# S5 phase: PSUM slot assignment of the late input projections and the operator flip, with one weight conversion and one projection issued earlier

A Trainium2 kernel in Tile, reviewed for correctness before it was run.

## The reference

~~~python
import math
import jax, jax.numpy as jnp
from jax import lax
import numpy as np
D_MODEL = 1024
BATCH = 1
SEQ = 512
DEPTH = 2
DEC_BATCH = 8
DEC_SEQ = 8
PAST_LEN = 4096
PAGE_SIZE = 128
N_META = 16
N_MIXERS = 2
N_LAYERS_A = (DEPTH + 1) // 2
N_LAYERS_B = DEPTH // 2
S5_WIDTH = D_MODEL
S5_GROUP = 16
S5_GROUPS = S5_WIDTH // S5_GROUP
S5_STATE = 64
RG_WIDTH = D_MODEL
RG_BLOCKS = 4
RG_BLOCK = RG_WIDTH // RG_BLOCKS
RG_CONV = 4
RG_C = 8.0
FF_WIDTH = 2816
FF_CONV = 3
DN_ALPHA = (2 * DEPTH) ** 0.25
DN_BETA = (8 * DEPTH) ** -0.25
LN_EPS = 1e-5
kernel_name = "s5_rglru_convffn_deepnorm_meta_step"
def layer_norm(x, g, b):
    xf = x.astype(jnp.float32)
    mu = jnp.mean(xf, -1, keepdims=True)
    var = jnp.mean(jnp.square(xf - mu), -1, keepdims=True)
    y = (xf - mu) * lax.rsqrt(var + LN_EPS) * g.astype(jnp.float32) + b.astype(jnp.float32)
    return y.astype(x.dtype)
def causal_dwconv(x, hist, w, b):
    K = w.shape[0]
    L = x.shape[1]
    xp = jnp.concatenate([hist.astype(x.dtype), x], axis=1)
    y = b + w[0] * xp[:, 0:L]
    for k in range(1, K):
        y = y + w[k] * xp[:, k:k + L]
    return y, xp[:, L:]
def _complex_combine(e1, e2):
    a1r, a1i, b1r, b1i = e1
    a2r, a2i, b2r, b2i = e2
    return (a1r * a2r - a1i * a2i,
            a1r * a2i + a1i * a2r,
            a2r * b1r - a2i * b1i + b2r,
            a2r * b1i + a2i * b1r + b2i)
def _real_combine(e1, e2):
    a1, b1 = e1
    a2, b2 = e2
    return a1 * a2, a2 * b1 + b2
def s5_mixer(x, h_re, h_im, w_in, lam_re, lam_im, log_step, b_re, b_im, c_re, c_im, d_skip, w_out):
    f32 = jnp.float32
    Bsz, L, _ = x.shape
    u = x @ w_in
    ug = u.astype(f32).reshape(Bsz, L, S5_GROUPS, S5_GROUP)
    step = jnp.exp(log_step.astype(f32))[:, None]
    lr, li = lam_re.astype(f32), lam_im.astype(f32)
    mag = jnp.exp(lr * step)
    ab_re, ab_im = mag * jnp.cos(li * step), mag * jnp.sin(li * step)
    den = lr * lr + li * li
    nr, ni = ab_re - 1.0, ab_im
    q_re = ((nr * lr + ni * li) / den)[..., None]
    q_im = ((ni * lr - nr * li) / den)[..., None]
    br, bi = b_re.astype(f32), b_im.astype(f32)
    bb_re = q_re * br - q_im * bi
    bb_im = q_re * bi + q_im * br
    bu_re = jnp.einsum('blgh,gph->blgp', ug, bb_re)
    bu_im = jnp.einsum('blgh,gph->blgp', ug, bb_im)
    hr, hi = h_re.astype(f32), h_im.astype(f32)
    bu_re = bu_re.at[:, 0].add(ab_re * hr - ab_im * hi)
    bu_im = bu_im.at[:, 0].add(ab_re * hi + ab_im * hr)
    a_re = jnp.broadcast_to(ab_re, bu_re.shape)
    a_im = jnp.broadcast_to(ab_im, bu_im.shape)
    _, _, s_re, s_im = lax.associative_scan(_complex_combine, (a_re, a_im, bu_re, bu_im), axis=1)
    y = (jnp.einsum('blgp,ghp->blgh', s_re, c_re.astype(f32))
         - jnp.einsum('blgp,ghp->blgh', s_im, c_im.astype(f32)))
    y = y.reshape(Bsz, L, S5_WIDTH) + d_skip.astype(f32) * u.astype(f32)
    gy = jax.nn.gelu(y).astype(x.dtype)
    vg = gy @ w_out
    out = vg[..., :D_MODEL] * jax.nn.sigmoid(vg[..., D_MODEL:])
    return out, s_re[:, -1], s_im[:, -1]
def rglru_mixer(x, h0, conv_hist, w_in, conv_w, conv_b, w_gates, b_gates, lam, w_out):
    f32 = jnp.float32
    Bsz, L, _ = x.shape
    z = x @ w_in
    gate = jax.nn.gelu(z[..., :RG_WIDTH])
    xc, new_hist = causal_dwconv(z[..., RG_WIDTH:], conv_hist, conv_w, conv_b)
    xg = xc.reshape(Bsz, L, RG_BLOCKS, RG_BLOCK)
    gts = jnp.einsum('blnc,ncd->blnd', xg, w_gates)
    r = jax.nn.sigmoid((gts[..., :RG_BLOCK].reshape(Bsz, L, RG_WIDTH) + b_gates[:RG_WIDTH]).astype(f32))
    i = jax.nn.sigmoid((gts[..., RG_BLOCK:].reshape(Bsz, L, RG_WIDTH) + b_gates[RG_WIDTH:]).astype(f32))
    log_a = -RG_C * r * jax.nn.softplus(-lam.astype(f32))
    a = jnp.exp(log_a)
    mult = jnp.sqrt(-jnp.expm1(2.0 * log_a))
    b = mult * (i * xc.astype(f32))
    b = b.at[:, 0].add(a[:, 0] * h0.astype(f32))
    _, h = lax.associative_scan(_real_combine, (a, b), axis=1)
    y = (h.astype(x.dtype) * gate) @ w_out
    return y, h[:, -1], new_hist
def conv_ffn(x, hist, w_up, conv_w, conv_b, w_down):
    up = x @ w_up
    upc, new_hist = causal_dwconv(up, hist, conv_w, conv_b)
    y = (jax.nn.gelu(upc[..., FF_WIDTH:]) * upc[..., :FF_WIDTH]) @ w_down
    return y, new_hist
def _trunk(h, s5_re0, s5_im0, rg_h0, rg_conv0, ff_conv0, p):
    s5r, s5i, rgh, rgc, ffc = [], [], [], [], []
    for i in range(DEPTH):
        j = i // N_MIXERS
        if i % N_MIXERS == 0:
            mix, sr, si = s5_mixer(h, s5_re0[j], s5_im0[j], p['s5_w_in'][j], p['s5_lam_re'][j],
                                   p['s5_lam_im'][j], p['s5_log_step'][j], p['s5_b_re'][j],
                                   p['s5_b_im'][j], p['s5_c_re'][j], p['s5_c_im'][j],
                                   p['s5_d'][j], p['s5_w_out'][j])
            s5r.append(sr)
            s5i.append(si)
        else:
            mix, hr, cb = rglru_mixer(h, rg_h0[j], rg_conv0[j], p['rg_w_in'][j], p['rg_conv_w'][j],
                                      p['rg_conv_b'][j], p['rg_w_gates'][j], p['rg_b_gates'][j],
                                      p['rg_lam'][j], p['rg_w_out'][j])
            rgh.append(hr)
            rgc.append(cb)
        h = layer_norm(DN_ALPHA * h + mix, p['ln_g'][i, 0], p['ln_b'][i, 0])
        f, fb = conv_ffn(h, ff_conv0[i], p['ffn_w_up'][i], p['ffn_conv_w'][i], p['ffn_conv_b'][i],
                         p['ffn_w_down'][i])
        ffc.append(fb)
        h = layer_norm(DN_ALPHA * h + f, p['ln_g'][i, 1], p['ln_b'][i, 1])
    return h, jnp.stack(s5r), jnp.stack(s5i), jnp.stack(rgh), jnp.stack(rgc), jnp.stack(ffc)
def setup_inputs(seed: int = 0) -> dict:
    key = jax.random.key(seed)
    ks = list(jax.random.split(key, 40))
    nrm = lambda k, s, sc: jax.random.normal(k, s, jnp.float32) * sc
    E, G, P, H = S5_WIDTH, S5_GROUPS, S5_STATE, S5_GROUP
    R, F = RG_WIDTH, FF_WIDTH
    lam_im = jnp.pi * jnp.arange(P, dtype=jnp.float32)
    a_c = jax.random.uniform(ks[20], (N_LAYERS_B, R), jnp.float32, 0.9, 0.999)
    s = a_c ** (1.0 / RG_C)
    s5_w_out = jnp.concatenate([nrm(ks[18], (N_LAYERS_A, E, D_MODEL), E ** -0.5 * DN_BETA),
                                nrm(ks[19], (N_LAYERS_A, E, D_MODEL), E ** -0.5)], axis=-1)
    return {
        "x_prompt": nrm(ks[0], (BATCH, SEQ, D_MODEL), 1.0),
        "x_sample": nrm(ks[1], (DEC_BATCH, DEC_SEQ, D_MODEL), 1.0),
        "state_s5_re": nrm(ks[2], (N_LAYERS_A, DEC_BATCH, G, P), 0.1),
        "state_s5_im": nrm(ks[3], (N_LAYERS_A, DEC_BATCH, G, P), 0.1),
        "state_rg_h": nrm(ks[4], (N_LAYERS_B, DEC_BATCH, R), 0.5),
        "state_rg_conv": nrm(ks[5], (N_LAYERS_B, DEC_BATCH, RG_CONV - 1, R), 1.0),
        "state_ffn_conv": nrm(ks[6], (DEPTH, DEC_BATCH, FF_CONV - 1, 2 * F), 1.0),
        "meta_tokens": nrm(ks[7], (N_META, D_MODEL), 1.0),
        "s5_w_in": nrm(ks[8], (N_LAYERS_A, D_MODEL, E), D_MODEL ** -0.5),
        "s5_lam_re": -0.5 + nrm(ks[9], (N_LAYERS_A, G, P), 0.01),
        "s5_lam_im": lam_im + nrm(ks[10], (N_LAYERS_A, G, P), 0.01),
        "s5_log_step": jax.random.uniform(ks[11], (N_LAYERS_A, G), jnp.float32,
                                          math.log(0.001), math.log(0.1)),
        "s5_b_re": nrm(ks[12], (N_LAYERS_A, G, P, H), (2 * H) ** -0.5),
        "s5_b_im": nrm(ks[13], (N_LAYERS_A, G, P, H), (2 * H) ** -0.5),
        "s5_c_re": nrm(ks[14], (N_LAYERS_A, G, H, P), 0.5),
        "s5_c_im": nrm(ks[15], (N_LAYERS_A, G, H, P), 0.5),
        "s5_d": nrm(ks[16], (N_LAYERS_A, E), 1.0),
        "s5_w_out": s5_w_out,
        "rg_w_in": nrm(ks[21], (N_LAYERS_B, D_MODEL, 2 * R), D_MODEL ** -0.5),
        "rg_conv_w": nrm(ks[22], (N_LAYERS_B, RG_CONV, R), RG_CONV ** -0.5),
        "rg_conv_b": nrm(ks[23], (N_LAYERS_B, R), 0.01),
        "rg_w_gates": nrm(ks[24], (N_LAYERS_B, RG_BLOCKS, RG_BLOCK, 2 * RG_BLOCK), RG_BLOCK ** -0.5),
        "rg_b_gates": nrm(ks[25], (N_LAYERS_B, 2 * R), 0.01),
        "rg_lam": jnp.log(s) - jnp.log1p(-s),
        "rg_w_out": nrm(ks[26], (N_LAYERS_B, R, D_MODEL), R ** -0.5 * DN_BETA),
        "ffn_w_up": nrm(ks[27], (DEPTH, D_MODEL, 2 * F), D_MODEL ** -0.5),
        "ffn_conv_w": nrm(ks[28], (DEPTH, FF_CONV, 2 * F), FF_CONV ** -0.5),
        "ffn_conv_b": nrm(ks[29], (DEPTH, 2 * F), 0.01),
        "ffn_w_down": nrm(ks[30], (DEPTH, F, D_MODEL), F ** -0.5 * DN_BETA),
        "ln_g": 1.0 + nrm(ks[31], (DEPTH, 2, D_MODEL), 0.02),
        "ln_b": nrm(ks[32], (DEPTH, 2, D_MODEL), 0.02),
    }
def reference(x_prompt, x_sample, state_s5_re, state_s5_im, state_rg_h, state_rg_conv, state_ffn_conv,
              meta_tokens, s5_w_in, s5_lam_re, s5_lam_im, s5_log_step, s5_b_re, s5_b_im, s5_c_re,
              s5_c_im, s5_d, s5_w_out, rg_w_in, rg_conv_w, rg_conv_b, rg_w_gates, rg_b_gates, rg_lam,
              rg_w_out, ffn_w_up, ffn_conv_w, ffn_conv_b, ffn_w_down, ln_g, ln_b):
    p = dict(s5_w_in=s5_w_in, s5_lam_re=s5_lam_re, s5_lam_im=s5_lam_im, s5_log_step=s5_log_step,
             s5_b_re=s5_b_re, s5_b_im=s5_b_im, s5_c_re=s5_c_re, s5_c_im=s5_c_im, s5_d=s5_d,
             s5_w_out=s5_w_out, rg_w_in=rg_w_in, rg_conv_w=rg_conv_w, rg_conv_b=rg_conv_b,
             rg_w_gates=rg_w_gates, rg_b_gates=rg_b_gates, rg_lam=rg_lam, rg_w_out=rg_w_out,
             ffn_w_up=ffn_w_up, ffn_conv_w=ffn_conv_w, ffn_conv_b=ffn_conv_b, ffn_w_down=ffn_w_down,
             ln_g=ln_g, ln_b=ln_b)
    bp = x_prompt.shape[0]
    dt = x_prompt.dtype
    h_p = jnp.concatenate([jnp.broadcast_to(meta_tokens[None].astype(dt), (bp, N_META, D_MODEL)),
                           x_prompt], axis=1)
    z_s5 = jnp.zeros((N_LAYERS_A, bp, S5_GROUPS, S5_STATE), jnp.float32)
    z_rgh = jnp.zeros((N_LAYERS_B, bp, RG_WIDTH), jnp.float32)
    z_rgc = jnp.zeros((N_LAYERS_B, bp, RG_CONV - 1, RG_WIDTH), dt)
    z_ffc = jnp.zeros((DEPTH, bp, FF_CONV - 1, 2 * FF_WIDTH), dt)
    yp, s5r_p, s5i_p, rgh_p, rgc_p, ffc_p = _trunk(h_p, z_s5, z_s5, z_rgh, z_rgc, z_ffc, p)
    ys, s5r_s, s5i_s, rgh_s, rgc_s, ffc_s = _trunk(x_sample, state_s5_re, state_s5_im, state_rg_h,
                                                    state_rg_conv, state_ffn_conv, p)
    return (yp[:, N_META:], ys, s5r_p, s5i_p, rgh_p, rgc_p, ffc_p, s5r_s, s5i_s, rgh_s, rgc_s, ffc_s)
_drawn_inputs = setup_inputs
def setup_inputs(seed=0):
    import zlib
    import numpy as np
    out = dict(_drawn_inputs(seed))
    spreads = {}
    factors = {'s5_lam_re': 4.127, 'rg_b_gates': 8.0, 'ffn_conv_b': 6.689}
    for name, (base, spread) in spreads.items():
        noise = np.random.default_rng([zlib.crc32(name.encode()), seed]).standard_normal(out[name].shape)
        drawn = base * np.exp(spread * noise) if base else spread * noise
        out[name] = __import__('jax').numpy.asarray(drawn.astype(out[name].dtype))
    for name, factor in factors.items():
        out[name] = (out[name] * factor).astype(out[name].dtype)
    return out
~~~

## The kernel before

This version passed the check below.

Parts that the change does not touch are left out, as marked.

~~~python
import math
from contextlib import ExitStack
import concourse.bass as bass
import concourse.tile as tile
from concourse import mybir
from concourse.masks import make_identity
F32 = mybir.dt.float32
F32R = mybir.dt.float32r
I32 = mybir.dt.int32
AF = mybir.ActivationFunctionType
ALU = mybir.AluOpType
P = 128
NT = 592
TP = 528
HALF = 296
C0 = 216
DM = 8
FT = 22
NP = 32
CH = 8
NK = 74
KP = 66
ALPHA = 4.0 ** 0.25
EPS = 1e-5
MAGIC = 1.5 * 2.0 ** 23
GROUPS = ((0, 8), (8, 15), (15, 22))
AHEAD = (8, 15)
NQ = 4
NG = 2 * NQ
SHARED = (2, 5, 7)
CENTER = 4
# ... lines 32 to 34 left out
SM_COLS = dict(fcw=(0, 264), fcb=(264, 352), rcw=(352, 384), rcb=(384, 392), bg=(392, 408), lam=(408, 416),
               lng=(416, 448), lnb=(448, 480), h0=(480, 544), rhist=(544, 736))
SM_N = 736
# ... lines 38 to 47 left out
def rg_keys():
    x = lambda n: [("rgin", DM + 2 * n), ("rgin", DM + 2 * n + 1)] if n < 4 else []
    gate = lambda n: [("rgin", 2 * n), ("rgin", 2 * n + 1)] if n < 4 else []
    keys = x(0) + x(1) + gate(0) + [("rgg", 0)]
    for n in range(1, 4):
        keys += x(n + 1) + [("rgg", n)] + gate(n)
    return keys + [("rgout", m) for m in range(DM)]
def trunk(tc, x, xn, s5p, s5bc, smp, fhist, w5i, w5o, wri, wrg, wro, wup, wdn, o_y, o_s5, o_rgh, o_rgc, o_ffc):
    nc = tc.nc
    V, G, A, T = nc.vector, nc.gpsimd, nc.scalar, nc.tensor
    with ExitStack() as ctx:
        cst = ctx.enter_context(tc.tile_pool(name="cst", bufs=1))
        wp = ctx.enter_context(tc.tile_pool(name="wp", bufs=1))
        hlp = ctx.enter_context(tc.tile_pool(name="hlp", bufs=1))
        rp = ctx.enter_context(tc.tile_pool(name="rp", bufs=1))
        RES = [rp.tile([P, NT], F32, name=f"res{m}") for m in range(DM)]
        pp = ctx.enter_context(tc.tile_pool(name="pp", bufs=1, space=bass.MemoryType.PSUM))
        order = [0, 1, 2, 3]
        def psum(i=None):
            i = order[0] if i is None else i
            order.remove(i)
            order.append(i)
            return pp.tile([P, 1024], F32, tag=f"mm{i}", name="mm")
# ... lines 71 to 92 left out
        def load(to):
            while at["load"] < min(to, len(keys)):
                src, kk = source(keys[at["load"]])
                t = wp.tile([P, 8, P], F32, tag="wraw", name="wraw", bufs=3)
# ... lines 97 to 99 left out
        def convert_hi(to):
            while at["hi"] < min(to, len(keys)):
                t, kk = raw[at["hi"]]
                hi = wp.tile([P, 8, P], F32R, tag="whi", name="whi", bufs=4)
# ... lines 104 to 106 left out
        def convert_lo(to, eng=V):
            while at["conv"] < min(to, len(keys)):
                t, kk = raw.pop(at["conv"])
                hi = ready[at["conv"]][0]
                lo = wp.tile([P, 8, P], F32R, tag="wlo", name="wlo", bufs=4)
# ... lines 112 to 114 left out
        def pump(load_to, conv_to, eng=V):
            load(load_to)
            while at["conv"] < min(conv_to, len(keys)):
                convert_hi(at["conv"] + 1)
                convert_lo(at["conv"] + 1, eng)
# ... lines 120 to 131 left out
        def part(ps, w, srcs, cols, k0=0, k1=None, first=True, last=True, wk=0):
            k1 = len(srcs) if k1 is None else k1
            into(ps[:, C0 + cols[0]:C0 + cols[1]], w, srcs, cols, k0, k1, first, last, wk)
        def into(out, w, srcs, cols, k0, k1, first, last, wk=0):
# ... lines 136 to 142 left out
        ident = cst.tile([P, P], F32, name="ident")
        make_identity(nc, ident)
        ones = cst.tile([P, P], F32, name="ones")
        V.memset(ones, 1.0 / 1024.0)
        sm = cst.tile([P, SM_N], F32, name="sm")
# ... lines 148 to 155 left out
        def hlpair():
            return (hlp.tile([P, NT], F32R, tag="hl", name="hi", bufs=16),
                    hlp.tile([P, NT], F32R, tag="hl", name="lo", bufs=16))
        def expm1_steps(pool, src, shape, name, both=True):
            def t(tag, dt=F32):
                return pool.tile(shape, dt, tag=f"ex_{tag}_{shape[1]}", name=f"{name}_{tag}")
# ... lines 162 to 180 left out
            ex = pool.tile(shape, F32, name=f"{name}_ex")
# ... lines 182 to 189 left out
            res = pool.tile(shape, F32, name=f"{name}_em1")
# ... lines 191 to 200 left out
        FULL = ((0, HALF), (HALF, NT))
        HX = [hlpair() for _ in range(DM)]
        GY, GL, GW = [None] * DM, {}, {}
        def glu_part(m, h, k1, ahead=True):
            if m not in GW:
                GW[m] = (weights(("s5out", m), ahead), weights(("s5out", m + DM), ahead))
            ps, k0 = GL.pop((m, h), None) or (psum(), 0)
            c0, c1 = FULL[h]
            for i, w in enumerate(GW[m]):
                for k in range(k0, k1):
                    mm3(ps[:, 512 * i:512 * i + HALF], w, k, GY[k][0][:, c0:c1], GY[k][1][:, c0:c1], k == 0, k == DM - 1)
            GL[m, h] = ps, k1
        with ExitStack() as c5:
            dp = c5.enter_context(tc.tile_pool(name="dp", bufs=1, space=bass.MemoryType.DRAM))
            s5 = c5.enter_context(tc.tile_pool(name="s5", bufs=1))
            sp0 = s5.tile([P, S5_N0], F32, name="sp0")
            nc.sync.dma_start(sp0, s5p[:, 0:S5_N0])
            sp1 = s5.tile([P, 2, NP, 8], F32, name="sp1")
            bB = s5.tile([P, DM, 2, NQ * 16], F32, name="bB")
            col = lambda n: sp0[:, S5_COLS[n][0]:S5_COLS[n][1]]
            lre, lim, ls, dsk = col("lre"), col("lim"), col("ls"), col("dsk")
            sb = s5.tile([P, 2 * CH - 1, 16], F32, name="lagsb")
            G.memset(sb[:, 0:CH - 1, :], 0.0)
            diag = s5.tile([P, 16], F32, name="diag")
# ... lines 225 to 227 left out
            bsts = [s5.tile([P, 2, NQ, 32], F32, name=f"bst{b}") for b in range(2)]
            for t in bsts:
                G.memset(t, 0.0)
            sel_a, sel_b = (s5.tile([P, NQ, 16, CH], F32, name=f"sel{n}") for n in range(2))
# ... lines 232 to 239 left out
            apr, api, nai = (s5.tile([P, NP, CH + 1], F32, name=f"ap{n}") for n in range(3))
            G.memset(apr[:, :, 0:1], 1.0)
            G.memset(api[:, :, 0:1], 0.0)
            def wide():
                return s5.tile([P, 2, HALF], F32, tag="t", name="t", bufs=4)
            stage = [RES[k] if k < 4 else wide().rearrange("p a t -> p (a t)") for k in range(DM)]
            def split_x(k, h):
                c = slice(HALF * h, HALF * h + HALF)
                nc.sync.dma_start(stage[k][:, c], x[k, :, c])
                A.activation(HX[k][0][:, c], stage[k][:, c], AF.Copy)
                V.tensor_tensor(HX[k][1][:, c], stage[k][:, c], HX[k][0][:, c].bitcast(F32), op=ALU.subtract)
            S = [P, NP]
            cnt = [0]
            def small(shape=None, dt=F32):
                cnt[0] += 1
                if shape is not None:
                    return s5.tile(shape, dt, name=f"pv{cnt[0]}")
                n, slots = cnt[0], NT // NP
                v = RES[DM - 1 - n // slots][:, NP * (n % slots):NP * (n % slots) + NP]
                return v if dt == F32 else v.bitcast(dt)
            ph8, qr, qi, m8 = small(S, I32), small(S), small(S), small(S)
            quarter = small([P, 1], I32)
# ... lines 262 to 323 left out
                yield V.tensor_tensor(ph2, ph1, ph1, op=ALU.add)
                yield V.tensor_tensor(ph4, ph2, ph2, op=ALU.add)
                yield V.tensor_tensor(ph8, ph4, ph4, op=ALU.add)
                den, t0 = small(), small()
                yield tt(lre, lre, ALU.mult, den)
                yield tt(lim, lim, ALU.mult, t0)
                yield tt(den, t0, ALU.add, den)
                yield V.reciprocal(den, den)
                yield tt(nr, lre, ALU.mult, qr)
                yield tt(ni, lim, ALU.mult, t0)
                yield tt(qr, t0, ALU.add, qr)
                yield tt(qr, den, ALU.mult, qr)
                yield tt(ni, lre, ALU.mult, qi)
                yield tt(nr, lim, ALU.mult, t0)
                yield tt(qi, t0, ALU.subtract, qi)
                yield tt(qi, den, ALU.mult, qi)
                yield V.tensor_scalar(nai, api, -1.0, None, op0=ALU.mult)
                yield tt(mag, mag, ALU.mult, m8)
                yield tt(m8, m8, ALU.mult, m8)
                yield tt(m8, m8, ALU.mult, m8)
            bb = s5.tile([P, DM, 2, NQ, 16], F32, name="bb")
            bT = bB.rearrange("p q a c -> p q (a c)")
            aT = s5.tile([P, DM // 2, P], F32, name="aT")
            apw = RES[4][:, 0:512].rearrange("p (q r i j) -> p q r i j", q=DM, r=2, i=NQ)
            def bbar(a0, a1):
                n = a1 - a0
                shape = [P, n, NQ, 16]
                t = wide()
                t1, t2 = (t[:, i, 0:64 * n].rearrange("p (q i h) -> p q i h", q=n, h=16) for i in range(2))
                qv = [v[:, NQ * a0:NQ * a1].rearrange("p (q i) -> p q i", i=NQ)[:, :, :, None].to_broadcast(shape)
                      for v in (qr, qi)]
                br, bi = (bB[:, a0:a1, a].rearrange("p q (i h) -> p q i h", h=16) for a in range(2))
                for (a, b, op), r in zip(((br, bi, ALU.subtract), (bi, br, ALU.add)), range(2)):
                    V.tensor_tensor(t1, a, qv[0], op=ALU.mult)
                    V.tensor_tensor(t2, b, qv[1], op=ALU.mult)
                    V.tensor_tensor(bb[:, a0:a1, r], t1, t2, op=op)
            sm8 = s5.tile([P, 2, NP, 8], F32, name="sm8")
            m8b = m8[:, :, None].to_broadcast([P, NP, 8])
            hold = s5.tile([P, NP, 2, 9], F32, name="hold")
            sxt = [s5.tile([P, 2, NQ, NK + 1], F32, name=f"sx{b}") for b in range(2)]
            for t in sxt:
                G.memset(t[:, :, :, 0:1], 0.0)
            PD = []
            U, XW, CC, BST, VV, BT, TOE = {}, {}, {}, {}, {}, {}, {}
            UT, UD, GD, PJ, PH, D0, ST, FL = {}, {}, {}, {}, {}, {}, {}, {}
            def by_group(dram):
                return dram.rearrange("c t -> (c t)").rearrange("(g p k) -> p g k", g=NG, k=NK)
            def project(m, h):
                if h == 0:
                    UT[m] = (weights(("s5in", m), False), s5.tile([P, NT], F32, tag="ut", name="ut", bufs=2))
                w, ut = UT[m]
                c0, c1 = FULL[h]
                ps = psum((0, 3)[len(PD) % 2])[:, 0:HALF]
                PD.append(m)
                for k in range(DM):
                    mm3(ps, w, k, HX[k][0][:, c0:c1], HX[k][1][:, c0:c1], k == 0, k == DM - 1)
                PJ[m, h] = ps
            def projected(m, h):
                c0, c1 = FULL[h]
                A.activation(UT[m][1][:, c0:c1], PJ.pop((m, h)), AF.Copy)
                if h == 1:
                    UD[m] = dp.tile([P, NT], F32, name=f"ud{m}")
                    nc.scalar.dma_start(UD[m], UT[m][1])
            def fetch_u(q):
                U[q] = s5.tile([P, NG, NK], F32, tag="u", name="u", bufs=3)
                nc.sync.dma_start(U[q], by_group(UD.pop(q)))
            def phases(a):
                n2 = 2 * NQ
                ph = s5.tile([P, NK, n2], I32, tag="ph", name="ph")
                V.tensor_copy(ph[:, 0, :], ph8[:, n2 * a:n2 * a + n2])
                n = 1
                while n < KP:
                    w = min(n, KP - n)
                    V.tensor_tensor(ph[:, n:n + w, :], ph[:, 0:w, :], ph[:, n - 1:n, :].to_broadcast([P, w, n2]),
                                    op=ALU.add)
                    n += w
                V.tensor_copy(ph[:, KP:NK, :], ph[:, 0:1, :].to_broadcast([P, NK - KP, n2]))
                pc = s5.tile([P, NK, n2], I32, tag="t", name="pc", bufs=4)
                V.tensor_tensor(pc.rearrange("p k q -> p (k q)"), ph.rearrange("p k q -> p (k q)"),
                                quarter.to_broadcast([P, NK * n2]), op=ALU.add)
                PH[a] = ph, pc
            def tables(a):
                for t, c in zip(PH.pop(a), (HALF, 0)):
                    for i in range(2):
                        A.activation(RES[2 * a + i][:, c:c + HALF].rearrange("p (q k) -> p q k", q=NQ),
                                     t[:, :, NQ * i:NQ * i + NQ].rearrange("p k i -> p i k"), AF.Sin,
                                     scale=2 * math.pi / 2.0 ** 32)
            def fetch_c(q):
                CC[q] = s5.tile([P, 256], F32, tag="bc", name="bc", bufs=2)
                nc.sync.dma_start(CC[q], s5bc[q, :, 128:384])
            def assemble(q):
                cc = CC[q].rearrange("p (a i g h) -> p a i g h", a=2, g=2, h=16)
                c = s5.tile([P, 2, NQ, 16], F32, tag="cq", name="cq", bufs=2)
                bst = bsts[q % 2]
                for g in range(2):
                    rows = slice(64 * g, 64 * g + 64)
                    A.activation(c[rows, 0], cc[rows, g, :, g, :], AF.Copy)
                    A.activation(c[rows, 1], cc[rows, 1 - g, :, g, :], AF.Copy, scale=-1.0)
                    for r in range(2):
                        A.activation(bst[rows, r, :, 16 * g:16 * g + 16], bb[rows, q, r], AF.Copy)
                CC[q] = c
            def turn(dst, srcs):
                pt = psum(2)
                for n, s_ in enumerate(srcs):
                    T.transpose(pt[:, n * P:(n + 1) * P], s_, ident)
                n = len(srcs)
                A.activation(dst, pt[:, 0:n * P].rearrange("p (n s) -> p n s", n=n), AF.Copy)
            def turn_b(a0, a1):
                turn(bT[:, a0:a1], [bb[:, q].rearrange("p r i h -> p (r i h)") for q in range(a0, a1)])
            def flip_b(q):
                BT[q] = s5.tile([P, 3, NQ * P], F32, tag="bt", name="bt")
                pt = psum(0 if q > 1 else 1).rearrange("p (r c) -> p r c", r=2)
                for i in range(NQ):
                    for r in range(2):
                        rows = slice(64 * r, 64 * r + 64)
                        T.matmul(pt[:, r, i * P:(i + 1) * P], sel_b[rows, i].rearrange("p h j -> p (h j)"),
                                 bT[rows, q, :], start=True, stop=True)
                FL[q] = pt
            def flipped(q):
                pt = FL.pop(q)
                A.activation(BT[q][:, 0:2], pt, AF.Copy)
                A.activation(BT[q][:, 2], pt[:, 1], AF.Copy, scale=-1.0)
            def spread(q):
                XW[q] = pt = psum(2).rearrange("p (r c) -> p r c", r=2)
                for i in range(NQ):
                    for r in range(2):
                        rows = slice(32 * (q % 2 * 2 + r), 32 * (q % 2 * 2 + r) + 32)
                        T.matmul(pt[:, r, i * P:(i + 1) * P], sel_a[rows, i].rearrange("p h j -> p (h j)"),
                                 aT[rows, q // 2, :], start=True, stop=True)
            def operators(q):
                b3, pt = BT.pop(q), XW[q]
                XW[q] = s5.tile([P, 2, 2, NQ * P], F32, tag="xw", name="xw")
                for r, part in enumerate((b3[:, 0:2], b3[:, 0:3:2])):
                    V.tensor_tensor(XW[q][:, r], part, pt[:, r:r + 1, :].to_broadcast([P, 2, NQ * P]), op=ALU.mult)
            def carries(q):
                c = CC[q]
                VV[q] = v = s5.tile([P, 4, NQ, CH, 16], F32, tag="v", name="v", bufs=2)
                sh = [P, NQ, CH, 16]
                for m, (a, b) in enumerate(((0, apr), (1, api), (0, nai), (1, apr))):
                    G.tensor_tensor(v[:, m], c[:, a, :, None, :].to_broadcast(sh),
                                    b[:, NQ * q:NQ * q + NQ, 1:CH + 1, None].to_broadcast(sh), op=ALU.mult)
            def lags(q):
                v, c, bst = VV[q], CC.pop(q), bsts[q % 2]
                pl = psum(0 if q < DM - 1 else 2)
                for n in range(2):
                    for i in range(NQ):
                        T.matmul(pl[32 * i:32 * i + 32, 0:16], bst[:, n, i, :], c[:, n, i, :], start=n == 0, stop=n == 1)
                for n in range(4):
                    for i in range(NQ):
                        T.matmul(pl[32 * i:32 * i + 32, 16:P], bst[:, n // 2, i, :],
                                 v[:, n, i, 0:CH - 1, :].rearrange("p d h -> p (d h)"), start=n == 0, stop=n == 3)
                BST[q] = pl
            def windows(q):
                pl = BST.pop(q)
                A.activation(sb[:, CH:2 * CH - 1, :].rearrange("p d h -> p (d h)"), pl[:, 16:P], AF.Copy)
                V.scalar_tensor_tensor(sb[:, CH - 1, :], diag, dsk[:, q:q + 1], pl[:, 0:16],
                                       op0=ALU.mult, op1=ALU.add)
                TOE[q] = dp.tile([NG, P, P], F32, name=f"td{q}")
                src = bass.AP(tensor=sb.tensor, offset=sb.offset, ap=[sb.ap[0], [16, CH], [1, P]])
                nc.sync.dma_start(TOE[q].rearrange("g (h j) c -> (g h) j c", j=CH), src)
            def fetch_lags(q):
                lagged = s5.tile([P, NG, P], F32, tag="lagged", name="lagged", bufs=2)
                nc.sync.dma_start(lagged, TOE[q].rearrange("g p c -> p g c"))
                TOE[q] = lagged
            def decays(q):
                d0 = s5.tile([P, NQ, NK], F32, tag="d0", name="d0")
# ... lines 490 to 493 left out
            def states(q):
                u, x_ = U[q], XW.pop(q)
                pb, pt = [], psum(1)
                for n, terms in enumerate(((x_[:, 0, 0], x_[:, 1, 1]), (x_[:, 1, 0], x_[:, 0, 1]))):
                    ps = pt[:, 512 * n:512 * n + HALF]
                    for i in range(NQ):
                        for t, w in enumerate(terms):
# ... lines 501 to 505 left out
                ST[q] = pb
            both = [P, 2, HALF]
            def scans(q):
                cs_ = RES[q].rearrange("p (a t) -> p a t", a=2)
# ... lines 510 to 535 left out
            def outputs(q):
                v, toe, u, sx = VV.pop(q), TOE.pop(q), U.pop(q), sxt[q % 2]
                gu = s5.tile([P, NG, NK], F32, tag="gu", name="gu", bufs=2)
                pt = psum(3)
                ps = [pt[:, 512 * g:512 * g + HALF] for g in range(2)]
                at_ = lambda g, i: ps[g][:, NK * i:NK * i + NK]
                for i in range(NQ):
# ... lines 543 to 554 left out
                GD[q] = dp.tile([P, NT], F32, name=f"gd{q}")
# ... lines 556 to 579 left out
            def some(n):
                for _ in range(n):
                    next(ahead, None)
            def convert_next():
                convert_hi(at["conv"] + 1)
                convert_lo(at["conv"] + 1)
            def projection(m, h):
                project(m, h)
                projected(m, h)
            with tc.manual_schedule():
                some(24)
                for k in range(DM):
                    split_x(k, 0)
                    if k == 0:
                        load(1)
                        convert_next()
                    some(1)
                    if k == 3:
                        load(2)
                project(0, 0)
                convert_next()
                project(1, 0)
                for k in range(DM):
# ... lines 603 to 609 left out
                some(20)
                convert_next()
                load(4)
                nc.sync.dma_start(sp1, s5p[:, S5_COLS["sre"][0]:S5_COLS["sim"][1]].rearrange(
# ... lines 614 to 619 left out
                some(20)
                convert_next()
                some(200)
                projected(1, 1)
                projection(2, 0)
                bbar(0, 2)
                projection(2, 1)
                load(6)
                turn(aT, [apw[:, 2 * n:2 * n + 2].rearrange("p q r i j -> p (q r i j)") for n in range(DM // 2)])
                turn_b(0, 2)
                convert_next()
                project(3, 0)
                flip_b(0)
                projected(3, 0)
                flipped(0)
                spread(0)
                phases(0)
                operators(0)
                convert_next()
                load(8)
                project(3, 1)
                fetch_u(0)
                tables(0)
                assemble(0)
                carries(0)
                decays(0)
                projected(3, 1)
                G.tensor_tensor(sm8[:, 0], sp1[:, 0], m8b, op=ALU.mult)
                G.tensor_tensor(sm8[:, 1], sp1[:, 1], m8b, op=ALU.mult)
                bbar(2, 5)
                assemble(1)
                flip_b(1)
                flipped(1)
                convert_next()
                fetch_c(2)
                nc.sync.dma_start(sm, smp)
                projection(4, 0)
                turn_b(2, 5)
                projection(4, 1)
                for s in range(DM):
                    last = s == DM - 1
                    run(ends, s - 1)
                    run(fetch_u, s + 1)
                    run(fetch_c, s + 3)
                    load(min(at["conv"] + 3, 12))
                    if 1 < s < DM - 1:
                        flipped(s + 1)
                    if at["conv"] < 12:
                        convert_hi(at["conv"] + 1)
                    states(s)
                    lags(s)
                    scans(s)
                    windows(s)
                    run(assemble, s + 2)
                    run(gy_hi, s - 3)
                    run(decays, s + 1)
                    if not last:
                        spread(s + 1)
                        operators(s + 1)
                    fetch_lags(s)
                    if s == 0:
                        projection(5, 0)
                        projection(5, 1)
                    if s == 1:
                        projection(7, 0)
                    run(outputs, s - 1)
                    run(fetch_gy, s - 2)
                    turned(s)
                    run(carries, s + 1)
                    run(flip_b, s + 2)
                    if at["conv"] < 12:
                        convert_lo(at["hi"])
                    if s == 0:
                        flipped(2)
                        phases(1)
                        tables(1)
                        convert_next()
                        projection(6, 0)
                        bbar(5, 8)
                        phases(2)
                        tables(2)
                        projection(6, 1)
                        turn_b(5, 8)
                        phases(3)
                        tables(3)
                    if s == 1:
                        projection(7, 1)
                    run(gy_lo, s - 3)
                    if s == 6:
                        GL[0, 0] = psum(0), 0
                        glu_part(0, 0, 4, False)
                a, b = DM - 2, DM - 1
                while at["conv"] < 12:
                    convert_next()
                glu_part(0, 0, 5, False)
                GL[0, 1] = psum(1), 0
                glu_part(0, 1, 5, False)
                ends(b)
                split_gy(a - 1)
                fetch_gy(a)
                residual(0, 4)
                outputs(b)
                load(15)
                GL[1, 0] = psum(2), 0
                glu_part(1, 0, 6, False)
                glu_part(0, 0, 6, False)
                glu_part(0, 1, 6, False)
                fetch_gy(b)
                split_gy(a)
                GL[1, 1] = psum(3), 0
                glu_part(1, 1, 6, False)
                for m in range(2):
                    for h in range(2):
                        glu_part(m, h, b, False)
                st = s5.tile([P, NP, 2, 9], F32, tag="gu", name="st", bufs=2)
                for r in range(2):
                    for g in range(2):
                        A.activation(st[64 * r:64 * r + 64, :, g, :], hold[64 * g:64 * g + 64, :, r, :], AF.Copy)
                nc.sync.dma_start(o_s5, st.rearrange("p n g s -> p (n g) s"))
                residual(4, 7)
                split_gy(b)
                residual(7, 8)
        wk = ctx.enter_context(tc.tile_pool(name="wk", bufs=1))
        def tmp():
            return wk.tile([P, NT], F32, tag="tmp", name="tmp", bufs=11)
        def hltiles():
            return [(wk.tile([P, NT], F32R, tag="hb", name="hi", bufs=16),
                     wk.tile([P, NT], F32R, tag="hb", name="lo", bufs=16)) for _ in range(DM)]
        def stat(tag):
            return wk.tile([P, NT], F32, tag=tag, name=tag)
        class Norm:
            def __init__(self, i, scale=1.0):
                self.i, self.eps = i, scale * EPS
                self.s1, self.s2, self.last, self.rest = stat("s1"), stat("s2"), None, i > 0
            def add(self, m, c):
                cs_ = slice(*c)
                z = RES[m][:, cs_]
                if m == 0:
                    A.activation(self.s2[:, cs_], z, AF.Square)
# ... lines 759 to 761 left out
                if m == DM - 1 and c[1] == NT and self.rest:
                    self.last = sq
                    return
                G.tensor_tensor(self.s1[:, cs_], RES[0][:, cs_] if m == 1 else self.s1[:, cs_], z, op=ALU.add)
                G.tensor_tensor(self.s2[:, cs_], self.s2[:, cs_], sq[:, cs_], op=ALU.add)
            def mean(self, c):
# ... lines 768 to 805 left out
            def apply(self, m, c, hl=None, out=None):
# ... lines 807 to 809 left out
                if hl is None:
                    y = out(m, c)
                    if c[1] == NT and m in SHARED:
                        G.tensor_tensor(z, z, self.rs, op=ALU.mult)
                        V.tensor_scalar(y, z, gm, bm, op0=ALU.mult, op1=ALU.add)
                    else:
                        V.scalar_tensor_tensor(z, z, gm, self.rs, op0=ALU.mult, op1=ALU.mult)
                        A.activation(y, z, AF.Identity, bias=bm)
# ... lines 818 to 844 left out
        def skewed(ms, prod, evac, norm, cols, hl, nxt, n, cuts, plan, slots=None, out=None, tail=4):
# ... lines 846 to 852 left out
            def pair(i, h):
                if slots is not None and i < 2:
                    ps = psum()
                    for j in (0, 1):
                        slots[end[i + 2 * j], h] = ps[:, 512 * j:512 * j + cols[h][1] - cols[h][0]]
            opened = []
            turn = list(order)
            with tc.manual_schedule():
# ... lines 861 to 868 left out
                prod(m, 1, 0, cuts[0])
                norm.pst = psum()
                norm.mean(cols[0])
                prod(m, 1, cuts[0], cuts[1])
# ... lines 873 to 875 left out
                prod(end[1], 1, 0, n)
                early = (lambda: evac(m, 1)) if tail == 4 else None
                norm.centered(cols[0], late=plan.get("late"), early=early)
                if tail == 4:
                    prod(end[2], 1, 0, n)
                def second(i):
                    evac(end[i], 1)
                    if tail == 4 and i == 1:
                        prod(end[3], 1, 0, n)
                todo = {k: [f if callable(f) else lambda i=f: second(i) for f in fs]
                        for k, fs in plan.items() if isinstance(k, int)}
                norm.applied(cols[0], hl, out, todo)
                c = cols[0]
                for i, key in zip((turn[1], turn[3]), nxt):
                    opened.append((psum(i), weights(key, False)))
                norm.pst = psum(turn[2])
                for k in range(DM):
                    for o in opened:
# ... lines 894 to 897 left out
                if nxt:
                    opened.append((psum(turn[0]), weights(nxt[2], False)))
                    part(*opened[2], hl, c)
                order.remove(turn[2])
# ... lines 902 to 916 left out
        def whole(slots, m, cols):
            ps = psum()
            for h, (c0, c1) in enumerate(cols):
                slots[m, h] = ps[:, C0 + c0:C0 + c1]
            slots[m, None] = ps[:, C0 + cols[0][0]:C0 + cols[1][1]]
        scr = cst.tile([P, 1], F32, name="scr")
# ... lines 923 to 931 left out
        def glu_evac(m, h):
            ps = GL.pop((m, h))[0]
            cs_ = slice(HALF * h, HALF * h + HALF)
            t = tmp()
            A.activation(t[:, cs_], ps[:, 512:512 + HALF], AF.Tanh, scale=0.5)
            V.scalar_tensor_tensor(t[:, cs_], t[:, cs_], 1.0, ps[:, 0:HALF], op0=ALU.add, op1=ALU.mult)
            V.scalar_tensor_tensor(RES[m][:, cs_], RES[m][:, cs_], 2.0 * ALPHA, t[:, cs_], op0=ALU.mult, op1=ALU.add)
            norm.add(m, FULL[h])
# ... lines 940 to 945 left out
        def ffn(l, *args):
            with tc.tile_pool(name=f"ff{l}", bufs=1) as fp:
                return ffn_in(fp, l, *args)
        def ffn_in(fp, l, HL, u0, d0, i_norm, hl_out, opened, nxt, out):
            uc = ((u0, HALF), (HALF, NT))
            dc = ((d0, HALF), (HALF, NT))
            hist = fp.tile([P, 2 * FT, 8, 2], F32, name="hist")
            nc.scalar.dma_start(hist, fhist[l])
            w0b = fcw[:, l, :, 0, None].to_broadcast([P, 2 * FT, 8])
            w1b = fcw[:, l, :, 1, None].to_broadcast([P, 2 * FT, 8])
            th = fp.tile([P, 2 * FT, 8], F32, name="th")
# ... lines 957 to 960 left out
            stg = fp.tile([P, 2 * FT, 9, 2], F32, name="stg")
            acts = {}
            ups = dict(zip((0, FT, 1), opened))
            def conv(m):
                ps, _ = ups.pop(m)
                X = lambda a, b: ps[:, C0 + a:C0 + b]
# ... lines 967 to 980 left out
            def finish_pair(q, av):
# ... lines 982 to 984 left out
                if q in AHEAD:
                    pair = tuple(fp.tile([P, NT], F32R, tag="act", name="act", bufs=4) for _ in range(2))
                else:
                    pair = hlpair()
                split(av, *pair, slice(d0, NT))
                acts[q] = pair
            def up_pair(q):
                for m in (q, q + FT):
                    if m not in ups:
                        ups[m] = (psum(), weights(("up", l, m)))
                        for c in uc:
                            part(*ups[m], HL, c)
# ... lines 997 to 1001 left out
            for g, (k0, k1) in enumerate(GROUPS):
# ... lines 1003 to 1013 left out
                def evac(m, h=None, g=g, slots=slots):
                    c0, c1 = dc[h] if h is not None else (d0, NT)
                    z = RES[m][:, c0:c1]
                    X = slots.pop((m, h))
                    if g == 0:
                        V.scalar_tensor_tensor(z, z, ALPHA, X, op0=ALU.mult, op1=ALU.add)
                    else:
                        V.tensor_tensor(z, X, z, op=ALU.add)
                    if g == len(GROUPS) - 1:
                        norm.add(m, dc[h])
                if g < len(GROUPS) - 1:
                    for m in range(DM):
                        whole(slots, m, dc)
# ... lines 1027 to 1039 left out
                nc.sync.dma_start(o_ffc[l], stg)
                hl = hltiles() if hl_out else None
                opened = skewed(list(range(3, DM)), prod, evac, norm, dc, hl, nxt, n, (4, 6),
                                PLAN if nxt else {0: [1], 3: [2], 4: [3]}, slots, out)
            return hl, opened
        PLAN = {"late": lambda: convert_hi(at["conv"] + 2),
# ... lines 1046 to 1049 left out
        sc = lambda name, n: wk.tile([P, n], F32, name=name)
# ... lines 1051 to 1068 left out
        hc = wk.tile([P, DM, 8, 3], F32, name="hc")
# ... lines 1070 to 1076 left out
        rgc = wk.tile([P, DM, 9, 3], F32, name="rgc")
        rgh = wk.tile([P, DM, 9], F32, name="rgh")
        rgs = ExitStack()
        rg = rgs.enter_context(tc.tile_pool(name="rg", bufs=1))
        YH, XC, GT = [], {}, {}
        gcols = ((U1, HALF), (HALF, NT))
        def rg_x(m, ps):
            X = lambda a, b: ps[:, C0 + a:C0 + b]
            w = [rcw[:, m, k:k + 1] for k in range(4)]
            xc = rg.tile([P, NT], F32, tag="xc", name="xc", bufs=4)
            with tc.high_priority() if m >= 4 else ExitStack():
                A.activation(xc, X(0, NT), AF.Identity, scale=w[3], bias=rcb[:, m:m + 1])
                sa = xc[:, TP:NT].rearrange("p (s q) -> p s q", q=8)
# ... lines 1090 to 1096 left out
            hi = rg.tile([P, NT], F32R, tag="xs", name="xhi", bufs=8)
            lo = rg.tile([P, NT], F32R, tag="xs", name="xlo", bufs=8)
            split(xc, hi, lo)
            XC[m] = (xc, hi, lo)
        def rg_gate(m, ps):
            gt = rg.tile([P, NT], F32, tag="gt", name="gt", bufs=3)
            A.activation(gt[:, U1:NT], ps[:, C0 + U1:C0 + NT], AF.Gelu_apprx_tanh)
            GT[m] = gt
        def rg_lru(n):
# ... lines 1106 to 1108 left out
            for m in (2 * n, 2 * n + 1):
                cell = []
                for mo in (m - 2 * n, m - 2 * n + 2):
                    ps = psum()
                    for c0, c1 in FULL:
                        for k in range(2):
# ... lines 1115 to 1134 left out
                ini = wk.tile([P, 8], F32, tag="ini", name="ini", bufs=2)
# ... lines 1136 to 1142 left out
        def rg_out(n, hs):
            for m, t in zip((2 * n, 2 * n + 1), hs):
                (V if n else G).tensor_tensor(t[:, U1:NT], t[:, U1:NT], GT[m][:, U1:NT], op=ALU.mult)
                yh, yl = hlpair()
                split(t, yh, yl, slice(U1, NT))
                YH.append((yh, yl))
        first = dict(zip((DM, DM + 1, DM + 2), opened))
        def rg_pair(n, base, cols, done):
            for m in (2 * n, 2 * n + 1) if n < 4 else ():
                if base + m in first:
                    ps, _ = first.pop(base + m)
                else:
                    ps, w = psum(), weights(("rgin", base + m))
                    for c in cols:
                        part(ps, w, HL2, c)
# ... lines 1158 to 1203 left out
def kernel(**inputs):
# ... lines 1205 to 1208 left out
    E = 1024
# ... lines 1210 to 1255 left out
    for n, v in ins.items():
        v = np.ascontiguousarray(v)
        arrays[f"in_{n}"] = v
        args.append(nc.dram_tensor(f"in_{n}", v.shape, mybir.dt.from_np(v.dtype), kind="ExternalInput").ap())
    for n, s in outs.items():
        args.append(nc.dram_tensor(n, s, F32, kind="ExternalOutput").ap())
# ... lines 1262 to 1274 left out
~~~

## The change

The change evens out the use of the four PSUM slots in the first two steps of the S5 loop. Projections 5 to 7 swap their slot parity, so that the first half uses slot 3 while slot 0 still serves the lag products, and the flip for block 2 goes to slot 1, which the scans have already emptied. A weight conversion moves between the two halves of projection 5, and the second half of projection 7 is issued before the flip for block 3. TensorE should then wait less for PSUM evacuation, with the arithmetic unchanged.

~~~diff
--- before.py
+++ after.py
@@ -372,9 +372,9 @@
                 if h == 0:
                     UT[m] = (weights(("s5in", m), False), s5.tile([P, NT], F32, tag="ut", name="ut", bufs=2))
                 w, ut = UT[m]
                 c0, c1 = FULL[h]
-                ps = psum((0, 3)[len(PD) % 2])[:, 0:HALF]
+                ps = psum((0, 3)[(len(PD) + (m > 4)) % 2])[:, 0:HALF]
                 PD.append(m)
                 for k in range(DM):
                     mm3(ps, w, k, HX[k][0][:, c0:c1], HX[k][1][:, c0:c1], k == 0, k == DM - 1)
                 PJ[m, h] = ps
@@ -431,9 +431,9 @@
             def turn_b(a0, a1):
                 turn(bT[:, a0:a1], [bb[:, q].rearrange("p r i h -> p (r i h)") for q in range(a0, a1)])
             def flip_b(q):
                 BT[q] = s5.tile([P, 3, NQ * P], F32, tag="bt", name="bt")
-                pt = psum(0 if q > 1 else 1).rearrange("p (r c) -> p r c", r=2)
+                pt = psum(0 if q > 2 else 1).rearrange("p (r c) -> p r c", r=2)
                 for i in range(NQ):
                     for r in range(2):
                         rows = slice(64 * r, 64 * r + 64)
                         T.matmul(pt[:, r, i * P:(i + 1) * P], sel_b[rows, i].rearrange("p h j -> p (h j)"),
@@ -678,15 +678,18 @@
                         operators(s + 1)
                     fetch_lags(s)
                     if s == 0:
                         projection(5, 0)
+                        convert_next()
                         projection(5, 1)
                     if s == 1:
                         projection(7, 0)
                     run(outputs, s - 1)
                     run(fetch_gy, s - 2)
                     turned(s)
                     run(carries, s + 1)
+                    if s == 1:
+                        projection(7, 1)
                     run(flip_b, s + 2)
                     if at["conv"] < 12:
                         convert_lo(at["hi"])
                     if s == 0:
@@ -701,10 +704,8 @@
                         projection(6, 1)
                         turn_b(5, 8)
                         phases(3)
                         tables(3)
-                    if s == 1:
-                        projection(7, 1)
                     run(gy_lo, s - 3)
                     if s == 6:
                         GL[0, 0] = psum(0), 0
                         glu_part(0, 0, 4, False)
~~~

## The check

The check is the build for the chip, then a run in the instruction-level simulator with its race detector on. The run must end, and the outputs must be finite and agree with the reference within bounds. The ways it can end:

A. it passes
B. a data race: two accesses to the same memory (SBUF, PSUM or DRAM) that nothing orders, a PSUM bank conflict among them
C. a semaphore race: a wait that different increments can meet, or an increment or clear that is not ordered with a wait and can change what the wait sees
D. deadlock or hang: instructions wait on each other for ever, whether the build finds the cycle, the simulator stops, or the run times out
E. NaN or inf turns up in an output or on the way
F. wrong values: finite, but they differ from the reference by more than the check allows
G. a read of memory that was never written or still holds another tile's data, or an access out of bounds
H. the build refuses the kernel: no space, an operand or instruction that the hardware rules do not allow, or a check of the builder such as low-precision accumulation
I. the chip stops the program with an error

## The review, before the run

The S5 section runs under `tc.manual_schedule()`, so the written order is the issue order. The main risk is a slot whose next tile is written before the old tile's last reader in program order. Each `mm{i}` tag has one buffer, so every tile on a slot must be fully read before the next `psum(i)` user writes.

**Projection slots.** `PD` has length 10 at `project(5, 0)`. The old slots were 0,3 for each of m = 5, 6 and 7. With `(m > 4)` added the sums are 11 to 16, so each of these m takes 3 then 0. For m ≤ 4 nothing changes. Every late projection is read at once by `projected`, so it leaves nothing pending.

**Step s = 0.**
- Slot 1: `states(0)` writes it and the scans consume it. `turned(0)` also precedes `flip_b(2)`, which now takes slot 1.
- Could `ends(0)`, one step later, still read that PSUM? After the loop `GL[0, 1] = psum(1), 0` and its matmuls come before `ends(b)`. Such a read would there only have made TensorE wait, so the passing version does not answer this.
- Slot 0: `lags(0)` is popped and read by `windows(0)` before `projection(5, 1)` and `projection(6, 1)` use the slot.
- Slot 3: the previous user, `projection(4, 1)`, is evacuated. `projection(5, 0)` and `projection(6, 0)` follow in turn.
- `flipped(2)` drains slot 1 inside the s == 0 block.

**Step s = 1.**
- `states(1)` takes slot 1 after `flipped(2)`.
- `lags(1)` takes slot 0 after `projected(6, 1)`, and `windows(1)` reads it.
- `projection(7, 0)` takes slot 3 and is drained before `outputs(0)` calls `psum(3)`.
- `projection(7, 1)` now wants slot 0, and `flip_b(3)` wants it too (`q > 2`). The flip stays unread until `flipped(3)` at s = 2. Left in its old place, the projection would have waited on a later reader. The move puts it before `run(flip_b, s + 2)`, so the order is windows(1), projection, evacuation, flip.
- At s = 2, `flipped(3)` runs before `lags(2)` reuses slot 0.

**Weight conversion.** The visible calls give `conv` = 7 at loop entry, and `convert_hi(at["conv"] + 1)` makes hi of key 7.
- The new `convert_next()` finds hi done and writes only lo of key 7, in key 3's `wlo` slot, freed by `project(3, 1)`.
- If a hidden line converts one key more, the slot is key 4's, also finished. A count of 9 would already have blocked the earlier hi allocation.
- The later `convert_lo(at["hi"])` becomes a no-op. The existing `convert_next()` then handles key 8 as before, so counters and raw-buffer pressure match from there on.
- The raw tile exists, since `load(8)` ran earlier.

**Other buffers.**
- `ut` has two buffers. UT[7] reuses UT[5]'s slot, whose outgoing DMA was issued in step 0.
- `BT` has one buffer. Its first write is in `flipped`, after `operators` has consumed the earlier one; this is unchanged.
- `bT` blocks 2 to 4 are written by `turn_b(2, 5)` before either flip.
- `HX` has its last reader earlier than before, and the GY pairs start at s = 3.
- The `t` and `xw` tags see no new allocation order.

**PSUM contents and layout.** The visible matmul groups set start on their first member. The Trainium skill's PSUM page says this clears the written bits over the bank and the quadrants touched, so stale data in another slot does not leak in. The flip still writes 512 columns in each of two banks, and the projections stay within 296 columns of one bank.

**Later slot order.** `order` depends on the last use of each slot. From s = 2 onward those calls are identical, so the GLU phase sees the same order.

**Numerics.** Operands, dtypes and accumulation order within each matmul group are unchanged.

**Least trusted place.** The s = 1 sequence of `projection(7, 1)` and `flip_b(3)` on slot 0 deserves the least trust. It closes by program order. The remaining doubt is hidden code in the loop calling `psum()` without an index.

Chances: A 93%, B 0.5%, C 0.3%, D 3%, E 0.2%, F 1.3%, G 0.5%, H 1%, I 0.2%.

Forecast: A

## The result

The version passed the check.

## An earlier try

An earlier version of this change deadlocked:

~~~text
DeadlockException: Deadlock detected!
Tile mm_1276 (needed by I-1277, InstMatmult from kernel.py::129) is waiting for a slot of tag 'mm0' of pool 'pp' (bufs=1); all of that tag's slots are held by mm_1265.
If the tiles on a line above must be live at the same time, raise bufs= for their tag or give some of them another tag.
  line 1263, in kernel: with tile.TileContext(nc) as tc:
~~~

From that version to this one:

~~~diff
--- before.py
+++ after.py
@@ -681,36 +681,36 @@
                         projection(5, 0)
                         convert_next()
                         projection(5, 1)
                     if s == 1:
                         projection(7, 0)
                     run(outputs, s - 1)
                     run(fetch_gy, s - 2)
                     turned(s)
                     run(carries, s + 1)
+                    if s == 1:
+                        projection(7, 1)
                     run(flip_b, s + 2)
                     if at["conv"] < 12:
                         convert_lo(at["hi"])
                     if s == 0:
                         flipped(2)
                         phases(1)
                         tables(1)
                         convert_next()
                         projection(6, 0)
                         bbar(5, 8)
                         phases(2)
                         tables(2)
                         projection(6, 1)
                         turn_b(5, 8)
                         phases(3)
                         tables(3)
-                    if s == 1:
-                        projection(7, 1)
                     run(gy_lo, s - 3)
                     if s == 6:
                         GL[0, 0] = psum(0), 0
                         glu_part(0, 0, 4, False)
                 a, b = DM - 2, DM - 1
                 while at["conv"] < 12:
                     convert_next()
                 glu_part(0, 0, 5, False)
                 GL[0, 1] = psum(1), 0
~~~

## Which parts matter

Each of these was run through the same check:

- the change without its part at lines 376 to 376 (from `ps = psum((0, 3)[len(PD) % 2])[:, 0:HALF]`) of the kernel before: passed the check
- the change without its part at lines 435 to 435 (from `pt = psum(0 if q > 1 else 1).rearrange("p (r c) -> p r c", r=2)`) of the kernel before: passed the check
- the change without its part at lines 682 to 682 (from `projection(5, 1)`) of the kernel before: passed the check

## Why

**Slot 0 at s = 1.** This is the riskiest place, and two runs decide it. At `project(7, 1)` `PD` has length 15, so `(len(PD) + (m > 4)) % 2` is 0 and the projection takes slot 0. `flip_b(3)` also takes slot 0 through `psum(0 if q > 2 else 1)`. Its tile stays unread until `flipped(3)`, which runs at s = 2.

In the earlier try the code order was `flip_b(3)`, then `projection(7, 1)`, then `flipped(3)`. The holder came first, the waiter second, and the read that frees the holder third. `projected(7, 1)` and `flipped(3)` are both ScalarE activations, so with the written order kept, the freeing read sits behind a read that needs the waiting matmuls.

The build reported this on `tag 'mm0'` with `bufs=1`. The reported line 129 lies in the left-out helper lines, not at `flip_b`'s own `T.matmul`, which fits `project`, a caller of `mm3`. The two versions differ only in where `projection(7, 1)` stands.

In the passing version the visible calls use slot 0 in this order:
- `lags(1)`, read by `windows(1)`;
- `projection(7, 1)`, read by its own `projected`;
- `flip_b(3)`, read by `flipped(3)` at s = 2, ahead of `lags(2)`.

Each tile's reader stands before the next tile's first write.

**Parity and move together.** Four combinations have been run:

| Parity change | Move | Outcome |
|---|---|---|
| no | no | passed (kernel before) |
| yes | no | deadlock (earlier try) |
| no | yes | passed (run without line 376) |
| yes | yes | passed |

The first row also lacks the other two parts. With the old parity, length 15 gives slot 3, so the late position of `projection(7, 1)` did not meet the flip's slot. The move is what makes the new parity safe.

**Slot 1 at s = 0.** `states(0)` writes it and `scans(0)` precedes `flip_b(2)`, which now takes slot 1. `flipped(2)` drains it in the s == 0 block, before `states(1)` calls `psum(1)`. Delaying `flipped(2)` past `states(1)` could give the same kind of cycle as above; that is not run. The version without the slot 1 choice also passed, because on slot 0 the flip for block 2 is drained by `flipped(2)` before either half of projection 6.

**Slots 0 and 3 for projections 5 and 6.** `PD` lengths 10 to 13 give slots 3, 0, 3, 0. Each projection is evacuated within `projection` itself. `windows(0)` reads `lags(0)` before slot 0 is used again. `projection(7, 0)` on slot 3 is drained before `outputs(0)` calls `psum(3)`.

**The extra `convert_next()`.** The visible calls leave `conv` at 7 on loop entry, and the step's `convert_hi(at["conv"] + 1)` has already made hi of that key. The added call therefore writes only lo, and the later `convert_lo(at["hi"])` finds nothing to do. The run without it passed, so it sets the time of the conversion and is not needed for correctness.

**Values.** No operand, dtype or accumulation order inside a matmul group changes.

**Not settled.** No run compares speeds. Left-out lines could hold further conversions, so the count of 7 is a count of visible calls. Versions that keep the parity change and the move but drop both other parts are not run.

## On a chip

Nothing shown is a run on a chip. The Trainium skill's page "PSUM — Partial Sum Buffer" says the chip neither arbitrates nor stalls when two engines meet in one bank and quadrant, so the new slot order there rests on the generated semaphores that the simulator's race detector has checked. Whether the new order saves TensorE time on a chip rests on nothing shown.

## The review in hindsight

The forecast was right. The deciding step was the slot count for `projection(7, 1)` and `flip_b(3)` at s = 1: both land on slot 0, the flip is "unread until `flipped(3)` at s = 2", and "Left in its old place, the projection would have waited on a later reader." The earlier try deadlocked in exactly that arrangement, and the review named this sequence as the least trusted place and closed it by program order.

The question about slot 1 was worth asking, and the pass shows no lock there. It asked whether `ends` might still read the tile of `states`, and looked at the passing version: after the loop, slot 1 is written again before `ends(b)`, where such a read would only have made TensorE wait.

The weight-key count relied on visible calls, and the review said what would differ if a hidden line converted one more. The run without the added `convert_next()` shows that a pass does not need that call.

## What to carry to other kernels

When a change reassigns fixed PSUM slots with one buffer each, list for every slot the writers and last readers in code order, with the slot index computed for each call. Look hardest at a tile that is written in one loop trip and read in the next: anything on its slot between the two whose own reader stands ahead of that read on the same engine, with the written order kept, can deadlock; move it ahead of the write, behind the read or to another slot. Two parts of one change can be safe together and deadlock when one is missing, as the new parity did without the move, so check them as a pair.
